# Streaming of expert weights through the four-slot ring: when the second matrix of each expert is loaded, and the semaphore counts for it

A Trainium2 kernel in raw Bass, reviewed for correctness before it was run.

## The reference

~~~python
import jax, jax.numpy as jnp
from jax import lax
import numpy as np
D_MODEL = 2048
BATCH = 1
SEQ = 256
DEPTH = 1
DEC_BATCH = 8
DEC_SEQ = 4
PAST_LEN = 2048
PAGE_SIZE = 128
D_MIX = D_MODEL
D_CONV = D_MIX // 2
D_POOL = D_MIX - D_CONV
CONV_HEADS = 8
CONV_WIDTH = 31
POOL_WINDOWS = (2, 4, 8, 16)
N_POOL_GROUPS = len(POOL_WINDOWS)
POOL_GROUP_DIM = D_POOL // N_POOL_GROUPS
POOL_MAX_W = max(POOL_WINDOWS)
N_EXPERT_GROUPS = 4
EXPERTS_PER_GROUP = 8
N_EXPERTS = N_EXPERT_GROUPS * EXPERTS_PER_GROUP
TOP_K_IN_GROUP = 2
D_EXPERT = 512
PROJ_COLS = 2 * D_CONV + D_POOL
EPS = 1e-6
kernel_name = "hymba_conv_pool_hiermoe_step"
def rmsnorm(x, g):
    xf = x.astype(jnp.float32)
    y = xf * lax.rsqrt(jnp.mean(xf * xf, axis=-1, keepdims=True) + EPS)
    return (y * g.astype(jnp.float32)).astype(x.dtype)
def layernorm(x, g, b):
    xf = x.astype(jnp.float32)
    mu = jnp.mean(xf, axis=-1, keepdims=True)
    var = jnp.mean(jnp.square(xf - mu), axis=-1, keepdims=True)
    y = (xf - mu) * lax.rsqrt(var + EPS)
    return (y * g.astype(jnp.float32) + b.astype(jnp.float32)).astype(x.dtype)
def conv_mixer(v, gate, buf, w_dw, b_dw, ln_g, ln_b):
    a = v * jax.nn.sigmoid(gate)
    ext = jnp.concatenate([buf.astype(a.dtype), a], axis=1)
    y = lax.conv_general_dilated(
        ext, w_dw[:, None, :], window_strides=(1,), padding='VALID',
        dimension_numbers=('NWC', 'WIO', 'NWC'), feature_group_count=D_CONV)
    y = layernorm(y + b_dw, ln_g, ln_b)
    return jax.nn.silu(y), ext[:, -(CONV_WIDTH - 1):]
def pool_mixer(u, buf, pos0, w_pool, pool_scale):
    B, T, _ = u.shape
    P = POOL_MAX_W - 1
    ext = jnp.concatenate([buf.astype(u.dtype), u], axis=1)
    c = jnp.cumsum(ext.astype(jnp.float32), axis=1)
    c = jnp.pad(c, ((0, 0), (1, 0), (0, 0)))
    pos = pos0 + jnp.arange(T, dtype=jnp.float32)
    means = []
    for g, w in enumerate(POOL_WINDOWS):
        sl = slice(g * POOL_GROUP_DIM, (g + 1) * POOL_GROUP_DIM)
        s = c[:, P + 1:P + 1 + T, sl] - c[:, P + 1 - w:P + 1 - w + T, sl]
        cnt = jnp.minimum(pos + 1.0, float(w))
        means.append(s / cnt[None, :, None])
    mean = jnp.concatenate(means, axis=-1)
    s = (mean - u.astype(jnp.float32)).astype(u.dtype)
    s = s.reshape(B, T, N_POOL_GROUPS, POOL_GROUP_DIM)
    out = jnp.einsum('btgc,gcd->btgd', s, w_pool).reshape(B, T, D_POOL) * pool_scale
    return out, ext[:, -P:]
def hier_moe(h, w_rg, b_rg, w_re, b_re, w_gate, w_up, w_down):
    B, T, D = h.shape
    hf = h.reshape(-1, D)
    N = hf.shape[0]
    glog = (hf @ w_rg).astype(jnp.float32) + b_rg.astype(jnp.float32)
    gprob = jax.nn.softmax(glog, axis=-1)
    g_sel = jnp.argmax(glog, axis=-1)
    p_g = jnp.take_along_axis(gprob, g_sel[:, None], axis=-1)
    elog = ((hf @ w_re).astype(jnp.float32) + b_re.astype(jnp.float32)).reshape(N, N_EXPERT_GROUPS, EXPERTS_PER_GROUP)
    elog_sel = jnp.take_along_axis(elog, g_sel[:, None, None], axis=1)[:, 0]
    top_v, top_i = lax.top_k(elog_sel, TOP_K_IN_GROUP)
    w_top = jax.nn.softmax(top_v, axis=-1) * p_g
    expert_id = g_sel[:, None] * EXPERTS_PER_GROUP + top_i
    gates = jnp.sum(jax.nn.one_hot(expert_id, N_EXPERTS, dtype=jnp.float32) * w_top[..., None], axis=1)
    y = jnp.zeros((N, D), jnp.float32)
    for e in range(N_EXPERTS):
        a = jax.nn.silu(hf @ w_gate[e]) * (hf @ w_up[e])
        y = y + gates[:, e:e + 1] * (a @ w_down[e]).astype(jnp.float32)
    return y.astype(h.dtype).reshape(B, T, D)
def layer(x, pos0, conv_buf, pool_buf, g_mix, w_in, w_dw, b_dw, ln_g, ln_b, w_pool, pool_scale, w_out,
          g_ffn, w_rg, b_rg, w_re, b_re, w_gate, w_up, w_down):
    h = rmsnorm(x, g_mix)
    p = h @ w_in
    v, gate, u = p[..., :D_CONV], p[..., D_CONV:2 * D_CONV], p[..., 2 * D_CONV:]
    yc, new_conv = conv_mixer(v, gate, conv_buf, w_dw, b_dw, ln_g, ln_b)
    yp, new_pool = pool_mixer(u, pool_buf, pos0, w_pool, pool_scale)
    x = x + jnp.concatenate([yc, yp], axis=-1) @ w_out
    x = x + hier_moe(rmsnorm(x, g_ffn), w_rg, b_rg, w_re, b_re, w_gate, w_up, w_down)
    return x, new_conv, new_pool
def setup_inputs(seed: int = 0) -> dict:
    key = jax.random.key(seed)
    ks = jax.random.split(key, 24)
    f = jnp.float32
    nrm = lambda k, shape, s: jax.random.normal(k, shape, f) * s
    return {
        "x_prompt": nrm(ks[0], (BATCH, SEQ, D_MODEL), 1.0),
        "x_sample": nrm(ks[1], (DEC_BATCH, DEC_SEQ, D_MODEL), 1.0),
        "state_conv": nrm(ks[2], (DEPTH, DEC_BATCH, CONV_WIDTH - 1, D_CONV), 0.5),
        "state_pool": nrm(ks[3], (DEPTH, DEC_BATCH, POOL_MAX_W - 1, D_POOL), 1.0),
        "g_mix": 1.0 + nrm(ks[4], (DEPTH, D_MODEL), 0.02),
        "w_in": nrm(ks[5], (DEPTH, D_MODEL, PROJ_COLS), D_MODEL ** -0.5),
        "w_dw": nrm(ks[6], (DEPTH, CONV_WIDTH, D_CONV), CONV_WIDTH ** -0.5),
        "b_dw": nrm(ks[7], (DEPTH, D_CONV), 0.02),
        "ln_g": 1.0 + nrm(ks[8], (DEPTH, D_CONV), 0.02),
        "ln_b": nrm(ks[9], (DEPTH, D_CONV), 0.02),
        "w_pool": nrm(ks[10], (DEPTH, N_POOL_GROUPS, POOL_GROUP_DIM, POOL_GROUP_DIM), POOL_GROUP_DIM ** -0.5),
        "pool_scale": 1.0 + nrm(ks[11], (DEPTH, D_POOL), 0.1),
        "w_out": nrm(ks[12], (DEPTH, D_MIX, D_MODEL), 0.5 * D_MIX ** -0.5),
        "g_ffn": 1.0 + nrm(ks[13], (DEPTH, D_MODEL), 0.02),
        "w_rg": nrm(ks[14], (DEPTH, D_MODEL, N_EXPERT_GROUPS), D_MODEL ** -0.5),
        "b_rg": nrm(ks[15], (DEPTH, N_EXPERT_GROUPS), 0.01),
        "w_re": nrm(ks[16], (DEPTH, D_MODEL, N_EXPERTS), D_MODEL ** -0.5),
        "b_re": nrm(ks[17], (DEPTH, N_EXPERTS), 0.01),
        "w_gate": nrm(ks[18], (DEPTH, N_EXPERTS, D_MODEL, D_EXPERT), D_MODEL ** -0.5),
        "w_up": nrm(ks[19], (DEPTH, N_EXPERTS, D_MODEL, D_EXPERT), D_MODEL ** -0.5),
        "w_down": nrm(ks[20], (DEPTH, N_EXPERTS, D_EXPERT, D_MODEL), D_EXPERT ** -0.5),
        "g_final": 1.0 + nrm(ks[21], (D_MODEL,), 0.02),
    }
def reference(x_prompt, x_sample, state_conv, state_pool, g_mix, w_in, w_dw, b_dw, ln_g, ln_b, w_pool,
              pool_scale, w_out, g_ffn, w_rg, b_rg, w_re, b_re, w_gate, w_up, w_down, g_final):
    xp, xs = x_prompt, x_sample
    conv_p, conv_s, pool_p, pool_s = [], [], [], []
    for l in range(DEPTH):
        wl = (g_mix[l], w_in[l], w_dw[l], b_dw[l], ln_g[l], ln_b[l], w_pool[l], pool_scale[l], w_out[l],
              g_ffn[l], w_rg[l], b_rg[l], w_re[l], b_re[l], w_gate[l], w_up[l], w_down[l])
        zc = jnp.zeros((xp.shape[0], CONV_WIDTH - 1, D_CONV), xp.dtype)
        zp = jnp.zeros((xp.shape[0], POOL_MAX_W - 1, D_POOL), xp.dtype)
        xp, ncp, npp = layer(xp, 0, zc, zp, *wl)
        xs, ncs, nps = layer(xs, PAST_LEN, state_conv[l], state_pool[l], *wl)
        conv_p.append(ncp); conv_s.append(ncs); pool_p.append(npp); pool_s.append(nps)
    y_prompt = rmsnorm(xp, g_final)
    y_sample = rmsnorm(xs, g_final)
    return (y_prompt, y_sample, jnp.stack(conv_p), jnp.stack(conv_s), jnp.stack(pool_p), jnp.stack(pool_s))
_drawn_inputs = setup_inputs
def setup_inputs(seed=0):
    import zlib
    import numpy as np
    out = dict(_drawn_inputs(seed))
    spreads = {}
    factors = {'ln_g': 3.552, 'b_rg': 68.228, 'g_final': 21.127, 'ln_b': 10.268, 'b_re': 6.452}
    for name, (base, spread) in spreads.items():
        noise = np.random.default_rng([zlib.crc32(name.encode()), seed]).standard_normal(out[name].shape)
        drawn = base * np.exp(spread * noise) if base else spread * noise
        out[name] = __import__('jax').numpy.asarray(drawn.astype(out[name].dtype))
    for name, factor in factors.items():
        out[name] = (out[name] * factor).astype(out[name].dtype)
    return out
~~~

## The kernel before

This version passed the check below.

Parts that the change does not touch are left out, as marked.

~~~python
import concourse.bass as bass
from concourse import mybir
from contextlib import ExitStack
F32 = mybir.dt.float32
I32 = mybir.dt.int32
ALU = mybir.AluOpType
ACT = mybir.ActivationFunctionType
AXX = mybir.AxisListType.X
P = 128
D = 2048
KT = D // P
SEQ, NSEQ, SLEN = 256, 8, 4
NS = NSEQ * SLEN
NTOK = SEQ + NS
TS = (128, 128, 32)
T0 = (0, 128, 256)
TT = len(TS)
LANDING = (2, 0, 1)
assert sum(TS) == NTOK and T0[2] == SEQ and TS[2] == NS
QC = D // 4
CT = 8
DC = CT * P
W, HC = 31, 30
PERC = 2 * W + 4
HP = 15
AEXT = HC + NTOK
ULINE = HP + SEQ + NSEQ * (HP + SLEN)
SM0 = HP + SEQ
NE, NG, EG = 32, 4, 8
FE = 512
NR = NG + NE
EPS = 1e-6
BIG = 1e30
BLK = 64
CAP = 64
OVP = (2 * NTOK // CAP + 1) // 2
PAIRS = NE // 2
NBLK = 2 * (PAIRS + OVP)
PAD = 4096
AWAKE_START = (7, 0, 0)
HISTB = (4, 6, 7, 5, 4, 6)
ROWB = (2, 3, 4, 0, 1)
SELB = (0, 1, 7, 0)
PARTB = ((0, 1, 6, 7), (4, 5, 2, 3))
GU_WORDS = KT * 2 * FE
SLOT = KT * FE
GATE_SLOT, UP_SLOT, DOWN_SLOT = (0, 0, 2, 1), (1, 3, 3, 2), (2, 1, 0, 3)
GATE_FILL, UP_FILL, DOWN_FILL = (1, 2, 2, 3), (1, 1, 2, 3), (1, 2, 3, 3)
EARLY_FILLS = (2, 2, 4, 2)
HEAD, TAIL = 4, 4
ROUNDS = (NE - HEAD - TAIL) // 4
WD_WORDS = (FE // P) * D
O_HT = 0
O_UL = O_HT + KT * NTOK
O_HIST = O_UL + CT * ULINE
O_ST = O_HIST + CT * NSEQ * HC
O_PROW = O_ST + CT * NTOK
O_AW = O_PROW + DC
O_HW = O_AW + 2 * AEXT
O_ACC = O_HW + 2 * NSEQ * (HC + SLEN)
O_VW = O_ACC + 2 * NTOK
O_SG = O_VW + 2 * NTOK
assert O_SG + 2 * NTOK <= GU_WORDS and CT * NTOK <= GU_WORDS - O_AW
O_MIX = GU_WORDS
O_WDR = O_MIX + CT * NTOK
O_WS = O_HIST
assert 4 * ULINE <= CT * NSEQ * HC
O_YC = O_MIX + KT * NTOK
O_AK = O_YC + CT * NTOK
AK = HC + NS
UK = HP + NS
O_UK = O_AK + CT * AK
assert 3 * TT * P <= 4 * NTOK and 4 * TT * NBLK <= KT * NR and D // 2 <= 4 * NTOK
assert D <= CT * NTOK and O_YC <= GU_WORDS + 3 * D
assert O_UK + CT * UK <= GU_WORDS + WD_WORDS
WSLOT = KT * 2 * P
class Chain:
    def __init__(self, engine, sem):
        self.engine, self.sem, self.base, self.n = engine, sem, 0, 0
    def step(self, ins):
        ins.then_inc(self.sem, 1)
        self.n += 1
    def link(self, ins):
        self.step(ins)
        self.engine.wait_ge(self.sem, self.base + self.n)
    def loop(self, i, per):
        self.start, self.per = self.base + self.n, per
        self.base, self.n = self.start + i * per, 0
    def end(self, times):
        assert self.n == self.per, (self.n, self.per)
        self.base, self.n = self.start + times * self.per, 0
def hybrid_decoder_step(nc, x_prompt, x_sample, state_conv, state_pool, g_mix, w_in, w_dw, b_dw, ln_g, ln_b,
                        w_pool, pool_scale, w_out, g_ffn, w_rg, b_rg, w_re, b_re, w_gate, w_up, w_down,
                        g_final, y_prompt, y_sample, conv_p, conv_s, pool_p, pool_s):
    ctx = ExitStack()
    with ctx:
        def sb(name, shape, dt=F32):
            return ctx.enter_context(nc.sbuf_tensor(name, shape, dt))
        def sem(name):
            return ctx.enter_context(nc.semaphore(name))
        yexp_dram = nc.dram_tensor("expert_rows", [NTOK * 4, D // 2], F32).ap()
        arena = sb("arena", [P, 4 * SLOT])
        x1r = sb("x1r", [P, TT, D])
        xT = sb("xT", [P, KT * NTOK])
        ysb = sb("ysb", [P, 2, 2 * FE])
        x1w = sb("x1w", [P, 4 * NTOK])
        wr = sb("wr", [P, KT * NR])
        ident = sb("ident", [P, P])
        ones = sb("ones", [P, P])
        earlier = sb("earlier", [P, P])
        pv = sb("pv", [64, P])
        pvT = sb("pvT", [P, 64])
        gfp = sb("gfp", [P, KT])
        wdT = sb("wdT", [P, CT * 32])
        wdw = sb("wdw", [P, 2, 32])
        rcol = sb("rcol", [P, 16])
        lns = sb("lns", [P, 4 * NTOK])
        wslot = sb("wslot", [P, NBLK])
# ... lines 119 to 179 left out
        ps = [ctx.enter_context(nc.psum_tensor(f"bank{b}", [P, 512], F32)) for b in range(8)]
# ... lines 181 to 206 left out
        ring = words(arena, 0, 4 * SLOT).rearrange("p (r w) -> p r w", r=4)
        wgu = [ring[:, g:u + 1:u - g, :].rearrange("p g (k f) -> p g k f", k=KT) for g, u in zip(GATE_SLOT, UP_SLOT)]
        wdn = [ring[:, r, :] for r in DOWN_SLOT]
        wgu_first = words(xT, D, D).rearrange("p (g k f) -> p g k f", g=2, k=2)
        wsl = [words(arena, 3 * SLOT + a * WSLOT, WSLOT).rearrange("p (k c) -> p k c", k=KT) for a in range(2)]
# ... lines 212 to 248 left out
        gate_in = [[sem(f"gate_in{s}{c}") for c in range(4)] for s in range(2)]
        up_in = [sem(f"up_in{c}") for c in range(4)]
        down_in = [sem(f"down_in{s}") for s in range(2)]
        ring_in = [sem(f"ring_in{r}") for r in range(4)]
        half31_in = [sem(f"half31_in{h}") for h in range(2)]
        st_out = sem("st_out")
# ... lines 255 to 298 left out
        xgT_mm = sem("xgT_mm")
        gu_used = sem("gu_used")
        at_mm = sem("at_mm")
        wd_used = sem("wd_used")
# ... lines 303 to 371 left out
        COL = 2 * P
        @block.sync
        def _(sp):
# ... lines 375 to 377 left out
            sp.dma_start(wsl[0][:, 0:KT // 2, :], win[:, 0:KT // 2, 0:COL]).then_inc(half_in, 16)
            sp.dma_start(wsl[0][:, KT // 2:KT, :], win[:, KT // 2:KT, 0:COL]).then_inc(slot_in[0], 16)
            sp.dma_start(wsl[1], win[:, :, DC:DC + COL]).then_inc(slot_in[1], 16)
            with sp.Fori(1, 4) as g:
                for a in range(2):
                    sp.wait_ge(vg_mm, 4 * g + 2 * a - 2)
                    sp.dma_start(wsl[a], win[:, :, bass.DynSlice(g * COL + a * DC, COL)]).then_inc(slot_in[a], 16)
            for c in range(4):
                sp.wait_ge(vg_mm if c < 2 else u_mm, 14 + 2 * c if c < 2 else 2 * c - 2)
                sp.dma_start(wsl[c % 2], win[:, :, 2 * DC + (3 - c) * COL:2 * DC + (4 - c) * COL]).then_inc(slot_in[c % 2], 16)
            sp.wait_ge(u_mm, 6)
            sp.dma_start(wsl[0][:, 0:CT, :], wpool).then_inc(slot_in[0], 16)
            def gate_part(e, m, k0, k1, done, src=wgate, slot=GATE_SLOT):
                w = src[:, bass.DynSlice(e, 1), k0:k1, :].rearrange("p o k f -> p (o k f)")
                sp.dma_start(ring[:, slot[m], k0 * FE:k1 * FE], w).then_inc(done, 16)
            def up_part(e, m, k0, k1, done):
                gate_part(e, m, k0, k1, done, wup, UP_SLOT)
            def load_first(e):
                for g, src in ((0, wgate), (1, wup)):
                    w = src[:, bass.DynSlice(e, 1), 0:2, :].rearrange("p o k f -> p (o k f)")
                    sp.dma_start(wgu_first[:, g, :, :].rearrange("p k f -> p (k f)"), w).then_inc(first_in, 16)
            def down_part(e, m, q, done):
                w = wdown[:, bass.DynSlice(e, 1), q // 2, q % 2, :].rearrange("p o d -> p (o d)")
                sp.dma_start(wdn[m][:, q * D:(q + 1) * D], w).then_inc(done, 16)
            def down_half(e, m, h, done):
                w = wdown[:, bass.DynSlice(e, 1), h, :, :].rearrange("p o j d -> p (o j d)")
                sp.dma_start(wdn[m][:, 2 * h * D:2 * (h + 1) * D], w).then_inc(done, 16)
            def down_whole(e, m, done):
                w = wdown[:, bass.DynSlice(e, 1), :, :, :].rearrange("p o h j d -> p (o h) (j d)")
                sp.dma_start(wdn[m].rearrange("p (h w) -> p h w", h=2), w).then_inc(done, 16)
            for c in range(8):
                if c == 0:
                    sp.wait_ge(u_mm, CT)
                elif c == 1:
                    sp.wait_ge(wp_mm, CT)
                else:
                    sp.wait_ge(o_mm, 2 * c - 2)
                sp.dma_start(wsl[(c + 1) % 2], wout[:, :, c * COL:(c + 1) * COL]).then_inc(slot_in[(c + 1) % 2], 16)
                if c == 1:
                    sp.wait_ge(st_out, 16 * 4)
                    sp.wait_ge(old_out, 16 * 2)
                if c in (1, 3):
                    gate_part(0, 0, 4 * (c - 1), 4 * (c + 1), ring_in[0])
                if c in (4, 5):
                    up_part(0, 0, 8 * (c - 4), 8 * (c - 3), ring_in[1])
                if c == 6:
                    sp.wait_ge(mix_ready, CT)
                    down_part(0, 0, 3, ring_in[2])
            sp.wait_ge(o_mm, KT - 2)
            up_part(1, 1, 8, KT, ring_in[3])
            sp.wait_ge(o_mm, KT)
            for q in range(3):
                down_part(0, 0, q, ring_in[2])
            up_part(1, 1, 2, 8, ring_in[3])
            sp.wait_ge(row_mm, 4 * TT)
            load_first(1)
            for c in range(4):
                sp.wait_ge(gu_used, c + 1)
                gate_part(1, 1, max(2, 4 * c), 4 * c + 4, gate_in[1][c])
                down_part(1, 1, c, down_in[1])
            for e in (2, 3):
                for c in range(4):
                    sp.wait_ge(wd_used, 4 * (e - 2) + c + 1)
                    gate_part(e, e, 4 * c, 4 * c + 4, gate_in[e % 2][c])
                for c in range(4):
                    sp.wait_ge(gu_used, 4 * (e - 1) + c + 1)
                    up_part(e, e, 4 * c, 4 * c + 4, up_in[c])
                    down_part(e, e, c, down_in[e % 2])
            def weights(e, m):
                first, second = (up_part, gate_part) if m == 1 else (gate_part, up_part)
                slots = (UP_SLOT[m], GATE_SLOT[m]) if m == 1 else (GATE_SLOT[m], UP_SLOT[m])
                sp.wait_ge(wd_used, 4 * e - 4)
                first(e, m, 0, KT, ring_in[slots[0]])
                sp.wait_ge(gu_used, 4 * e)
                second(e, m, 0, KT, ring_in[slots[1]])
                down_whole(e, m, ring_in[DOWN_SLOT[m]])
            with sp.Fori(0, ROUNDS) as j:
                for m in range(4):
                    weights(HEAD + 4 * j + m, m)
            for m in range(2):
                weights(NE - TAIL + m, m)
            for e in (NE - 2, NE - 1):
                m = e % 4
                for c in range(4):
                    sp.wait_ge(wd_used, 4 * (e - 2) + c + 1)
                    gate_part(e, m, 4 * c, 4 * c + 4, gate_in[e % 2][c])
                for c in range(4):
                    sp.wait_ge(gu_used, 4 * (e - 1) + c + 1)
                    up_part(e, m, 4 * c, 4 * c + 4, up_in[c])
                if e == NE - 2:
                    down_whole(e, m, ring_in[DOWN_SLOT[m]])
                else:
                    for h in range(2):
                        down_half(e, m, h, half31_in[h])
            sp.wait_ge(over_ready, 1)
            n_over = sp.value_load(eid_i[0:1, 2 * OVP:2 * OVP + 1], min_val=0, max_val=2 * OVP)
            with sp.If(n_over > 0):
                sp.wait_ge(x1n_ready, 2)
                with sp.Fori(0, OVP) as j:
                    for s in range(2):
                        e = sp.value_load(eid_i[0:1, bass.DynSlice(2 * j + s, 1)], min_val=0, max_val=NE - 1)
                        sp.wait_ge(gu_used, 4 * (NE + 2 * j + s))
                        sp.wait_ge(wd_used, 4 * (NE + 2 * j + s))
                        gate_part(e, s, 0, KT, first_in)
                        up_part(e, s, 0, KT, first_in)
                        down_whole(e, s, first_in)
                    for s in range(2):
                        sp.wait_ge(y_out[s], 16 * (PAIRS + j) + 16 - 16 * s)
                        sp.sem_inc(scattered, 1)
            by_token = yexp_dram.rearrange("(t c) d -> t (c d)", c=4)
            sp.wait_ge(zero_out, 16)
            for s in range(2):
                sp.wait_ge(y_out[s], 16 * (PAIRS - s))
            sp.wait_ge(gu_used, 4 * (NE - 1) + 2)
            for t in range(2):
                for c in range(2):
                    sp.dma_start(yg[:, t, c, :], by_token[T0[t]:T0[t] + P, c * D:(c + 1) * D]).then_inc(yg_in[t][c], 16)
            sp.wait_ge(gu_used, 4 * NE)
            for c in range(2):
                for q in range(4):
                    d0 = c * D + q * QC
                    sp.dma_start(yq[NS * q:NS * (q + 1), c, :], by_token[SEQ:NTOK, d0:d0 + QC]).then_inc(yq_in[c], 16)
            sp.dma_start(gfin, g_final[None, :].to_broadcast([P, D])).then_inc(gfin_in, 16)
            for q in range(4):
                sp.dma_start(gfq[NS * q:NS * (q + 1), :], g_final[None, q * QC:(q + 1) * QC].to_broadcast([NS, QC])).then_inc(gfin_in, 16)
            sp.wait_ge(out_ready, 1)
            sp.dma_start(y_prompt[0, 0:P, :], yg[:, 0, 0, :]).then_inc(fin_out, 16)
            sample_rows = y_sample.rearrange("b t d -> (b t) d")
            sp.wait_ge(out_ready, 2)
            for q in range(4):
                sp.dma_start(sample_rows[:, q * QC:(q + 1) * QC], yq[NS * q:NS * (q + 1), 0, :]).then_inc(fin_out, 16)
            sp.wait_ge(fin_out, 16 * 7)
        @block.tensor
        def _(pe):
            def stay_awake(n, bank=1):
                for _ in range(n):
                    pe.matmul(ps[bank][:, 0:P], ones[:, :], ones[:, :], start=True, stop=True)
            pe.wait_ge(const_ready, 2)
            for i, t in enumerate(LANDING):
                stay_awake(AWAKE_START[i], 6)
                if i == TT - 1:
                    pe.wait_ge(pv_in, 16 * 6)
                    pe.transpose(ps[7][:, 0:64], pv[:, :], ident[0:64, 0:64]).then_inc(pvT_mm, 1)
                pe.wait_ge(x_in[t], 16)
                n = TS[t]
# ... lines 523 to 577 left out
            for cc in range(2):
                values_unscaled(cc, scale_rows if cc else None).then_inc(vg_mm, 1)
            taps_and_states()
            pe.wait_ge(slot_in[1], 16)
            for cc in range(2):
                dense(2 + cc, 1, cc, hT, each=hT_ready if cc == 0 else None).then_inc(vg_mm, 1)
            pe.wait_ge(v_evac, 2)
            with pe.Fori(1, 4) as g:
# ... lines 586 to 596 left out
            def pool_inputs(m):
                c, r = m % 2, m // 2
                pe.wait_ge(slot_in[c], 16 * (5 + r))
                if r == 0:
                    pe.wait_ge(v_evac if c == 0 else g_evac, CT)
                else:
                    pe.wait_ge(u_evac[c], 2)
                for cc in range(2):
                    if m == 3 and cc == 1:
                        pe.wait_ge(sq_ready, 1)
                        channel_sum(5, sqw[:, 0:2, :]).then_inc(sumsq_mm, 1)
                    dense(2 * c + cc, c, cc, hT, between=sum_of_channels if m == 2 and cc == 1 else None).then_inc(u_mm, 1)
            def sum_of_channels():
                pe.wait_ge(sum_ready, 1)
# ... lines 611 to 677 left out
            for n in range(KT):
                a = 1 - n % 4 // 2
                if n % 2 == 0:
                    pe.wait_ge(slot_in[a], 16 * (n // 4) + (16 * 7 if a else 16 * 8))
                if n >= 2:
                    pe.wait_ge(x1_ready[n % 2], n // 2)
                if n == 0:
                    pe.wait_ge(st_ready, 4)
                    pe.wait_ge(wrs_ready, 1)
                    pe.matmul(ps[5][:, 0:NTOK], zero[:, :], mixT[:, 0, :], start=True, stop=False)
                elif n > 1:
                    dense(n % 2, a, n % 2, mixT, between=first_squares if n == KT - 1 else None).then_inc(o_mm, 1)
                if n >= 2 and n % 2 == 0:
                    router(n // 2 - 1)
            token_rows(0)
            router(KT // 2 - 1).then_inc(router_mm, 1)
            pe.wait_ge(x1_squared, KT // 2 + 1)
            square_sums((sq_pair[1][:, 1, :],))
            pe.matmul(ps[7][:, 0:TT], zero[:, :], ones[:, 0:TT], start=False, stop=True).then_inc(norm_mm, 1)
            token_rows(1)
            pe.wait_ge(both_ready, 1)
            pe.wait_ge(logT_ready, 1)
            for t in range(TT):
                last = pe.matmul(ps[6][0:TS[t], t * NR:(t + 1) * NR], logT[:, T0[t]:T0[t] + TS[t]], both[0:BLK + NR, :], start=True, stop=True)
            last.then_inc(logit_mm, 1)
            for i in range(2, 6):
                token_rows(i)
            def ranks(bank, at, n, picks):
                pe.matmul(ps[bank][:, at:at + TT * n], earlier[:, :], picks, start=True, stop=False)
                for b in range(TT - 1):
                    last = pe.matmul(ps[bank][:, at + (b + 1) * n:at + TT * n].rearrange("p (t e) -> p t e", e=n), ones[:, :],
                                     picks[:, b:b + 1, :].to_broadcast([P, TT - 1 - b, n]), start=False, stop=(b == TT - 2))
                return last
            pe.wait_ge(first_pick, 1)
            ranks(7, 0, 2, picked[:, :, :]).then_inc(first_rank_mm, 1)
            for i in range(6, 4 * TT):
                token_rows(i)
            def all_ranks():
                pe.wait_ge(pick_ready, 1)
                ranks(6, 0, NE, rc[:, :, :]).then_inc(rank_mm, 1)
                for b in range(TT):
                    last = pe.matmul(ps[5][:, 0:NE], ones[0:TS[b], :], rc[0:TS[b], b, :], start=(b == 0), stop=(b == TT - 1))
                last.then_inc(rank_mm, 1)
            pe.wait_ge(row_evac, 4 * TT)
            pe.wait_ge(rest_zero, 2)
            def select(m, b):
                if b == 0:
                    if isinstance(m, int) and m == 0:
                        pe.wait_ge(first_hot, 1)
                    else:
                        pe.wait_ge(hot_ready, m)
                if b == 3:
                    pe.wait_ge(xgT_ready, 4 * m + 1)
                for k in range(4 * b, 4 * b + 4):
                    for t in range(TT):
                        last = pe.matmul(ps[SELB[b]][:, (k % 4) * P:(k % 4 + 1) * P], x1r[:, t, k * P:(k + 1) * P], hot[:, t, :],
                                         start=(t == 0), stop=(t == TT - 1))
                last.then_inc(xgT_mm, 1)
            def rows_by_gate_up(s, m, k0, k1, first=False):
                for k in range(k0, k1):
                    w = wgu_first[:, :, k, :] if first and k < 2 else wgu[m][:, :, k, :]
                    for h in range(2):
                        mm = pe.matmul(ps[4 + s][BLK * h:BLK * (h + 1), :], xgT[:, k, BLK * s:BLK * (s + 1)],
                                       w[:, :, 256 * h:256 * (h + 1)], start=(k == 0), stop=(k == KT - 1))
                return mm
            def early_gate_up(e, c):
                if e == 0:
                    if c == 0:
                        pe.wait_ge(ring_in[0], 32)
                        pe.wait_ge(ring_in[1], 32)
                    return
                if e == 1:
                    if c == 0:
                        pe.wait_ge(first_in, 32)
                        pe.wait_ge(ring_in[3], 32)
                else:
                    pe.wait_ge(up_in[c], 16 * (e - 1 if e < HEAD else e - NE + 5))
                pe.wait_ge(gate_in[e % 2][c], 16 * (e // 2 + (e % 2) if e < HEAD else e - NE + 4))
            def early_down(e, q):
                if q == 0:
                    if e == 0:
                        pe.wait_ge(ring_in[2], 64)
                    else:
                        pe.wait_ge(down_in[e % 2], 64 * (e // 2 + e % 2))
            def ring_gate_up(m, rounds):
                pe.wait_ge(ring_in[GATE_SLOT[m]], 16 * (3 * rounds + GATE_FILL[m] + EARLY_FILLS[GATE_SLOT[m]]))
                pe.wait_ge(ring_in[UP_SLOT[m]], 16 * (3 * rounds + UP_FILL[m] + EARLY_FILLS[UP_SLOT[m]]))
            def ring_down(m, rounds):
                pe.wait_ge(ring_in[DOWN_SLOT[m]], 16 * (3 * rounds + DOWN_FILL[m] + EARLY_FILLS[DOWN_SLOT[m]]))
            def pair(i, m0, rounds=None, first=False, ahead=True, last=False, over=None):
                for s in range(2):
                    n, m = 2 * i + s, m0 + s
                    for c in range(4):
                        if first and s == 0:
                            for b in ((0, 1), (), (2, 3), ())[c]:
                                select(0, b)
                            if c == 0:
                                all_ranks()
                        if s == 0:
                            pe.wait_ge(xgT_ready, 4 * i + c + 1)
                        if over is not None:
                            if c == 0:
                                pe.wait_ge(first_in, 48 * (2 * over + s + 1) + 32)
                        elif last or rounds is None:
                            early_gate_up(n, c)
                        elif c == 0:
                            ring_gate_up(m, rounds)
                        rows_by_gate_up(s, m, 4 * c, 4 * c + 4, first and s == 1).then_inc(gu_used, 1)
                    if first and s == 1:
                        pe.wait_ge(dst_ready, 2)
                    if ahead:
                        for b in ((0,), (1, 2, 3))[s] if first else (2 * s, 2 * s + 1):
                            select(i + 1, b)
                    if last and s == 0:
                        pe.wait_ge(last_ready, 1)
                        for t in range(TT):
                            ins = pe.transpose(ps[7][:, T0[t]:T0[t] + TS[t]], last_hot[0][0:TS[t], t, :], ident[0:TS[t], 0:TS[t]])
                        ins.then_inc(last_mm, 1)
                    pe.wait_ge(a_ready, n + 1)
                    for j in range(2):
                        mm = pe.transpose(ps[6][:, j * P:(j + 1) * P], a_sb[:, j * P:(j + 1) * P], ident[:, :])
                    mm.then_inc(at_mm, 1)
                    pe.wait_ge(aT_ready, n + 1)
                    def down(q, col):
                        half, j = q // 2, q % 2
                        for h in range(2):
                            mm = pe.matmul(ps[2 + col][BLK * h:BLK * (h + 1), :],
                                           aT[:, j * P + BLK * half:j * P + BLK * (half + 1)],
                                           wdn[m][:, q * D + 1024 * h + 512 * col:q * D + 1024 * h + 512 * (col + 1)],
                                           start=(q == 0), stop=(q == 3))
                        return mm
                    if last and s == 1:
                        for col in range(2):
                            for q in range(4):
                                if col == 0 and q % 2 == 0:
                                    pe.wait_ge(half31_in[q // 2], 16)
                                mm = down(q, col)
                                if col == 1:
                                    mm.then_inc(wd_used, 1)
                                elif q == 3:
                                    mm.then_inc(last_down, 1)
                    else:
                        for q in range(4):
                            if over is None and rounds is None:
                                early_down(n, q)
                            elif over is None and q == 0:
                                ring_down(m, rounds)
                            down(q, 0)
                            down(q, 1).then_inc(wd_used, 1)
                    if first and s == 0:
                        pe.wait_ge(oh_ready, 1)
                        for c in range(2 * TT):
                            mm = pe.matmul(ps[7][:, 0:2 * NBLK].rearrange("p (v s) -> p v s", v=2), ohw[0:TS[c % TT], c, :],
                                           tables[0:TS[c % TT], :, c, :], start=(c == 0), stop=(c == 2 * TT - 1))
                        mm.then_inc(tab_mm, 1)
            pair(0, 0, first=True)
            pair(1, 2)
            with pe.Fori(0, ROUNDS) as j:
                for r in range(2):
                    pair(HEAD // 2 + 2 * j + r, 2 * r, rounds=j)
            pair(PAIRS - 2, 0, rounds=ROUNDS)
            pe.wait_ge(over_ready, 1)
            n_over = pe.value_load(eid_i[0:1, 2 * OVP:2 * OVP + 1], min_val=0, max_val=2 * OVP)
            pair(PAIRS - 1, 2, rounds=ROUNDS, ahead=False, last=True)
            with pe.If(n_over > 0):
                with pe.Fori(0, OVP) as j:
                    for b in range(4):
                        select(PAIRS + j, b)
                    pair(PAIRS + j, 0, ahead=False, over=j)
                pe.wait_ge(y1_ready, NE + 2 * OVP)
            pe.wait_ge(lastT_ready, 1)
            for t in range(2):
                if t == 1:
                    pe.wait_ge(act_over, 1)
                for m in range(2):
                    pe.wait_ge((y0_ready, y1_ready)[m], NE)
                    for h in range(2):
# ... lines 855 to 870 left out
        def _(act):
# ... lines 872 to 983 left out
            def residual_in_order():
                for t in range(2):
                    act.copy(x1n[:, t, :].rearrange("r (p k) -> r p k", k=KT), x1p[:, t, :, :]).then_inc(x1n_ready, 1)
            def pair(i, first=False, last=False):
                for s in range(2):
                    n = 2 * i + s
                    if last and s == 1:
                        residual_in_order()
                    else:
                        act.wait_ge(ysb_free[s], i + 1)
                    act.wait_ge(gu_used, 4 * n + 4)
                    act.activation(sl_sb[:, :], ps[4 + s][:, 0:256], ACT.Silu).then_inc(sl_ready, 1)
                    act.wait_ge(at_mm, n + 1)
                    act.copy(aT[:, :], ps[6][:, 0:256]).then_inc(aT_ready, 1)
                    if first and s == 0:
                        act.wait_ge(dst_ready, 2)
                    if last and s == 1:
# ... lines 1001 to 1004 left out
                        act.activation(ylast[:, 512:1024], ps[3][:, :], ACT.Copy, scale=dyn(wslot, n, 1)).then_inc(y1_ready, 1)
                    else:
                        act.wait_ge(wd_used, 4 * n + 4)
                        act.activation(ysb[:, s, 0:512], ps[2][:, :], ACT.Copy, scale=dyn(wslot, n, 1)).then_inc(y0_ready, 1)
            pair(0, first=True)
            with act.Fori(1, PAIRS - 1) as i:
                pair(i)
# ... lines 1012 to 1022 left out
            for t in range(2):
                for c, to in ((0, ss), (1, ssp)):
                    act.wait_ge(part_added, 4 * t + 4 if c else 4 * t + 3)
                    act.activation(yg[:, t, 1, c * (D // 2):(c + 1) * (D // 2)], yg[:, t, 0, c * (D // 2):(c + 1) * (D // 2)],
                                   ACT.Square, accum_out=to[:, t:t + 1]).then_inc(act_chain, 1)
# ... lines 1028 to 1037 left out
        def _(dve):
# ... lines 1039 to 1077 left out
            with dve.Fori(0, 4) as g:
# ... lines 1079 to 1084 left out
                for w in range(W):
                    for cc in range(2):
                        src, dst = aw[:, cc, w:w + SEQ], acc[:, cc, 0:SEQ]
                        fin = dyn(arena, O_YC + (2 * g + cc) * NTOK, SEQ)
                        if w == 0:
                            ins = dve.tensor_scalar(dst, src, wdw[:, cc, 0:1], wdw[:, cc, W:W + 1], ALU.mult, ALU.add)
                        else:
                            dve.wait_ge(conv_chain, PERC * g + 2 * w + cc - 1)
                            ins = dve.scalar_tensor_tensor(out=(fin if w == W - 1 else dst), in0=src, scalar=wdw[:, cc, w:w + 1],
                                                           in1=dst, op0=ALU.mult, op1=ALU.add)
                        ins.then_inc(conv_chain, 1)
# ... lines 1096 to 1124 left out
            def add_squares(n):
                dve.wait_ge(x1_squared, n + 1)
                if n == 1:
                    dve.tensor_tensor(sq_sum, sq_pair[0], sq_pair[1], ALU.add).then_inc(sq_added, 2)
                else:
                    dve.wait_ge(sq_added, n)
                    dve.tensor_tensor(sq_sum, sq_sum, sq_pair[n % 2], ALU.add).then_inc(sq_added, 1)
# ... lines 1132 to 1165 left out
            iota32 = iof[:, None, 0:NE].to_broadcast([P, TT, NE])
            def first(onehot, values, top, tmp, n, iota, mark=ALU.is_equal):
                link(dve.tensor_tensor(tmp, values, over(top, n), ALU.is_equal))
                link(dve.scalar_tensor_tensor(out=tmp, in0=tmp, scalar=-64.0, in1=iota, op0=ALU.mult, op1=ALU.add))
                link(dve.tensor_reduce(ix[:, :, :], tmp, AXX, ALU.min))
                link(dve.scalar_tensor_tensor(out=onehot, in0=iota, scalar=-64.0, in1=over(ix[:, :, :], n), op0=ALU.add, op1=mark))
            first(r4c[:, :, :], gl, g1[:, :, :], r4d[:, :, :], NG, iota4, mark=ALU.not_equal)
            dve.wait_ge(first_rank_mm, 1)
            ch.step(dve.tensor_copy(first_rank[:, :, :].rearrange("p t e -> p (t e)"), ps[7][:, 0:2 * TT]))
# ... lines 1175 to 1183 left out
            link(dve.tensor_reduce(m1[:, :, :], sel[:, :, :], AXX, ALU.max))
            first(oh1[:, :, :], sel[:, :, :], m1[:, :, :], ra[:, :, :], NE, iota32)
            link(dve.scalar_tensor_tensor(out=sel[:, :, :].rearrange("p t e -> p (t e)"), in0=oh1[:, :, :].rearrange("p t e -> p (t e)"),
                                          scalar=-2 * BIG, in1=sel[:, :, :].rearrange("p t e -> p (t e)"), op0=ALU.mult, op1=ALU.add))
            link(dve.tensor_reduce(m2[:, :, :], sel[:, :, :], AXX, ALU.max))
            dve.tensor_tensor(dl[:, :, :], m2[:, :, :], m1[:, :, :], ALU.subtract).then_inc(act_in, 1)
            first(oh2[:, :, :], sel[:, :, :], m2[:, :, :], ra[:, :, :], NE, iota32)
            link(dve.tensor_tensor(rc[:, :, :], oh1[:, :, :], oh2[:, :, :], ALU.add))
            dve.sem_inc(pick_ready, 1)
            slots = iof[:, None, 0:P].to_broadcast([P, TT, P])
            def one_hot(m):
                dve.tensor_scalar(slot[:, :, :], slot[:, :, :], float(-P), None, ALU.add).then_inc(key_ready, 1)
                dve.wait_ge(key_ready, m)
                for c, dst in ((0, hot0), (1, hot)):
                    dve.tensor_tensor(dst, slots, slot[:, c, :][:, :, None].to_broadcast([P, TT, P]), ALU.is_equal).then_inc(hot_chain, 1)
                dve.wait_ge(hot_chain, 3 * m - 1)
                dve.tensor_tensor(hot, hot, hot0, ALU.add).then_inc(hot_chain, 1)
# ... lines 1201 to 1292 left out
            def last_one_hot():
# ... lines 1294 to 1299 left out
                link(dve.memset(lastP, 0.0))
            def pair(i, first=False, ahead=True, last=False):
                for s in range(2):
                    n = 2 * i + s
# ... lines 1304 to 1306 left out
                    dve.tensor_tensor(a_sb[:, :].rearrange("p (j f) -> p f j", j=2), sl_sb[:, :].rearrange("p (f j) -> p f j", j=2),
                                      ps[4 + s][:, 256:512].rearrange("p (f j) -> p f j", j=2), ALU.mult).then_inc(a_ready, 1)
                    if first and s == 0:
                        results_table()
                        dve.wait_ge(dst_ready, 2)
# ... lines 1312 to 1324 left out
                    if not (last and s == 1):
                        dve.wait_ge(wd_used, 4 * n + 4)
                        dve.tensor_scalar(ysb[:, s, 512:1024], ps[3][:, :], dyn(wslot, n, 1), None, ALU.mult).then_inc(y1_ready, 1)
            pair(0, first=True)
            rest_of_routing()
            with dve.Fori(1, PAIRS - 1) as i:
# ... lines 1331 to 1365 left out
        def _(pool):
# ... lines 1367 to 1451 left out
            def scatter(i, last=False, over=False):
                for s in range(2):
# ... lines 1454 to 1458 left out
                    if not (isinstance(i, int) and i == 0):
                        pool.wait_ge(y_out[s], 16 * i - 16 * (s if over else 0))
                    pool.sem_inc(ysb_free[s], 1)
                    if isinstance(i, int) and i == 0:
# ... lines 1463 to 1482 left out
_INS = ["x_prompt", "x_sample", "state_conv", "state_pool", "g_mix", "w_in", "w_dw", "b_dw", "ln_g", "ln_b", "w_pool",
        "pool_scale", "w_out", "g_ffn", "w_rg", "b_rg", "w_re", "b_re", "w_gate", "w_up", "w_down", "g_final"]
_OUTS = [(1, SEQ, D), (NSEQ, SLEN, D), (1, 1, HC, DC), (1, NSEQ, HC, DC), (1, 1, HP, DC), (1, NSEQ, HP, DC)]
def kernel(**inputs):
# ... lines 1487 to 1492 left out
    for name in _INS:
        a = _np.ascontiguousarray(inputs[name])
        arrays[f"in_{name}_dram"] = a
        args.append(nc.dram_tensor(f"in_{name}_dram", a.shape, _mybir.dt.from_np(a.dtype), kind="ExternalInput").ap())
    for i, shape in enumerate(_OUTS):
        args.append(nc.dram_tensor(f"out_{i}_dram", shape, _mybir.dt.float32, kind="ExternalOutput").ap())
# ... lines 1499 to 1502 left out
~~~

## The change

In the steady loop, each expert's second weight matrix goes into the slot that the previous expert's gate/up matmuls are still reading. The change splits that load in two, so the first eight k-tiles can be fetched once the previous expert has finished its first two chunks, rather than all four. The tensor engine likewise waits for each half only when it reaches it, which hides more of the weight traffic. The halves are counted on the existing `up_in[0]` and `up_in[1]`, so each ring semaphore now receives two fills per round instead of three.

~~~diff
--- before.py
+++ after.py
@@ -43,10 +43,11 @@
 SELB = (0, 1, 7, 0)
 PARTB = ((0, 1, 6, 7), (4, 5, 2, 3))
 GU_WORDS = KT * 2 * FE
 SLOT = KT * FE
+LEAD_SLOT = (0, 3, 2, 1)
 GATE_SLOT, UP_SLOT, DOWN_SLOT = (0, 0, 2, 1), (1, 3, 3, 2), (2, 1, 0, 3)
-GATE_FILL, UP_FILL, DOWN_FILL = (1, 2, 2, 3), (1, 1, 2, 3), (1, 2, 3, 3)
+LEAD_FILL, DOWN_FILL, ROUND_FILLS = (1, 1, 2, 2), (1, 1, 2, 2), (2, 2, 2, 2)
 EARLY_FILLS = (2, 2, 4, 2)
 HEAD, TAIL = 4, 4
 ROUNDS = (NE - HEAD - TAIL) // 4
 WD_WORDS = (FE // P) * D
@@ -444,13 +445,13 @@
                     up_part(e, e, 4 * c, 4 * c + 4, up_in[c])
                     down_part(e, e, c, down_in[e % 2])
             def weights(e, m):
                 first, second = (up_part, gate_part) if m == 1 else (gate_part, up_part)
-                slots = (UP_SLOT[m], GATE_SLOT[m]) if m == 1 else (GATE_SLOT[m], UP_SLOT[m])
                 sp.wait_ge(wd_used, 4 * e - 4)
-                first(e, m, 0, KT, ring_in[slots[0]])
-                sp.wait_ge(gu_used, 4 * e)
-                second(e, m, 0, KT, ring_in[slots[1]])
+                first(e, m, 0, KT, ring_in[LEAD_SLOT[m]])
+                for h in range(2):
+                    sp.wait_ge(gu_used, 4 * e - 2 + 2 * h)
+                    second(e, m, 8 * h, 8 * h + 8, up_in[h])
                 down_whole(e, m, ring_in[DOWN_SLOT[m]])
             with sp.Fori(0, ROUNDS) as j:
                 for m in range(4):
                     weights(HEAD + 4 * j + m, m)
@@ -750,21 +751,24 @@
                     if c == 0:
                         pe.wait_ge(first_in, 32)
                         pe.wait_ge(ring_in[3], 32)
                 else:
-                    pe.wait_ge(up_in[c], 16 * (e - 1 if e < HEAD else e - NE + 5))
+                    pe.wait_ge(up_in[c], 16 * (e - 1 if e < HEAD or c < 2 else e - NE + 5))
                 pe.wait_ge(gate_in[e % 2][c], 16 * (e // 2 + (e % 2) if e < HEAD else e - NE + 4))
             def early_down(e, q):
                 if q == 0:
                     if e == 0:
                         pe.wait_ge(ring_in[2], 64)
                     else:
                         pe.wait_ge(down_in[e % 2], 64 * (e // 2 + e % 2))
-            def ring_gate_up(m, rounds):
-                pe.wait_ge(ring_in[GATE_SLOT[m]], 16 * (3 * rounds + GATE_FILL[m] + EARLY_FILLS[GATE_SLOT[m]]))
-                pe.wait_ge(ring_in[UP_SLOT[m]], 16 * (3 * rounds + UP_FILL[m] + EARLY_FILLS[UP_SLOT[m]]))
+            def ring_gate_up(n, m, rounds, c):
+                if c == 0:
+                    r = LEAD_SLOT[m]
+                    pe.wait_ge(ring_in[r], 16 * (ROUND_FILLS[r] * rounds + LEAD_FILL[m] + EARLY_FILLS[r]))
+                pe.wait_ge(up_in[c // 2], 16 * (n - 1))
             def ring_down(m, rounds):
-                pe.wait_ge(ring_in[DOWN_SLOT[m]], 16 * (3 * rounds + DOWN_FILL[m] + EARLY_FILLS[DOWN_SLOT[m]]))
+                r = DOWN_SLOT[m]
+                pe.wait_ge(ring_in[r], 16 * (ROUND_FILLS[r] * rounds + DOWN_FILL[m] + EARLY_FILLS[r]))
             def pair(i, m0, rounds=None, first=False, ahead=True, last=False, over=None):
                 for s in range(2):
                     n, m = 2 * i + s, m0 + s
                     for c in range(4):
@@ -779,10 +783,10 @@
                             if c == 0:
                                 pe.wait_ge(first_in, 48 * (2 * over + s + 1) + 32)
                         elif last or rounds is None:
                             early_gate_up(n, c)
-                        elif c == 0:
-                            ring_gate_up(m, rounds)
+                        elif c % 2 == 0:
+                            ring_gate_up(n, m, rounds, c)
                         rows_by_gate_up(s, m, 4 * c, 4 * c + 4, first and s == 1).then_inc(gu_used, 1)
                     if first and s == 1:
                         pe.wait_ge(dst_ready, 2)
                     if ahead:
~~~

## The check

The check is the build for the chip, then a run in the instruction-level simulator with its race detector on. The run must end, and the outputs must be finite and agree with the reference within bounds. The ways it can end:

A. it passes
B. a data race: two accesses to the same memory (SBUF, PSUM or DRAM) that nothing orders, a PSUM bank conflict among them
C. a semaphore race: a wait that different increments can meet, or an increment or clear that is not ordered with a wait and can change what the wait sees
D. deadlock or hang: instructions wait on each other for ever, whether the build finds the cycle, the simulator stops, or the run times out
E. NaN or inf turns up in an output or on the way
F. wrong values: finite, but they differ from the reference by more than the check allows
G. a read of memory that was never written or still holds another tile's data, or an access out of bounds
H. the build refuses the kernel: no space, an operand or instruction that the hardware rules do not allow, or a check of the builder such as low-precision accumulation
I. the chip stops the program with an error

## The review, before the run

**Slot reuse (data).** Lead slots are `LEAD_SLOT = (0, 3, 2, 1)`. Each one last held the down matrix of expert e-2, and `wd_used >= 4*e - 4` covers that. The second matrix goes to slots 1, 0, 3, 2 for m = 0..3, each last read as a gate or up matrix by expert e-1.
- Half h=0 writes k 0..7 after `gu_used >= 4e-2`, when chunks 0 and 1 of e-1 are done.
- Half h=1 writes k 8..15 after `4e`.
- `down_whole` follows the `4e` wait, and its slots 2, 1, 0, 3 are free by then.

Gate and up use the same k-major layout, so the halves line up. Safe.

**Ring counts.** Two fills per round and slot:
- ring 0: lead m=0, then down m=2
- ring 1: down m=1, then lead m=3
- ring 2: down m=0, then lead m=2
- ring 3: lead m=1, then down m=3

`LEAD_FILL` and `DOWN_FILL` agree with this. As a tail check, expert 30's down waits ring 0 at 16*(12+2+2) = 256. The fills are 2 early + 12 in rounds + lead 28 + down 30 = 16 transfers, which matches. Each refill follows a consumed wait on the previous fill. Safe.

**`up_in` totals.** Experts 2 and 3 bring `up_in[0..3]` to 32. Experts 4..29 add 16 each to `up_in[0]` and `up_in[1]`, so after expert n they hold 16*(n-1), as `ring_gate_up` expects. For experts 30 and 31, c<2 gives 16*(e-1) and c>=2 gives 48 and 64. The arithmetic is right.

**Two transfers in flight on one `up_in`.** A correct total is not enough. The Trainium skill's page "DMA: Bandwidth & Descriptors" says a DMA posts its 16 as partial increments, and that two DMAs in flight on one semaphore can satisfy a wait meant for the first. So where a wait counts the earlier transfer without the next, as on `up_in`, the earlier transfer must be known complete before the next is issued.
- Steady loop, h=0: issue at `4e-2` follows e-1's c=0 wait on `up_in[0]`. Closed.
- Steady loop, h=1: issue at `4e` follows e-1's c=2 wait on `up_in[1]`. Closed.
- Entry, e=4: expert 3 waits `up_in[0]` and `up_in[1]` at c=0 and c=1, before 14 and 16. Closed.
- Exit, e=30, c=0: `gu_used >= 117` follows expert 29's c=0 wait on `up_in[0]`. Closed.
- Exit, e=30, c=1: `sp.wait_ge(gu_used, 4 * (e - 1) + c + 1)` is 118, so only chunks 0 and 1 of expert 29 are finished. Expert 29 waits for `up_in[1]` only at c=2, through `pe.wait_ge(up_in[c // 2], 16 * (n - 1))`, value 448. Nothing here is closed.

At the e=30, c=1 point, expert 29's h=1 transfer (432 to 448, issued at `gu_used >= 116`) may still be in flight. SP then issues expert 30's c=1 transfer on the same `up_in[1]`. The intervening waits are `wd_used` 113..116 for expert 28's down and `gu_used` 117; neither implies that h=1 landed. Being on the same SP queue does not order completion either.

PE's wait for 448 can therefore be met partly by expert 30's increments while k 8..15 of expert 29's gate is incomplete. The old kernel had no such overlap, because `up_in` was idle from expert 3 to expert 30. The path runs every time.

**Deadlock.** Every PE wait names a transfer that SP issues before the `gu_used` or `wd_used` it blocks on. Expert 29's h=1 needs only 116. No cycle.

**Overflow path.** It uses `first_in` only. Unchanged.

**Shapes and numerics.** The same matmuls run in the same order, and `8 * h, 8 * h + 8` covers KT=16. No new operands or allocations.

**Least trusted place:** `up_in[1]` where the two-half loop hands over to the four-chunk tail at experts 29 and 30. It would be reported as a semaphore race. A pass is possible only if the detector treats the two SP transfers as ordered.

A 18%, B 6%, C 69%, D 2%, E 0.5%, F 2%, G 1%, H 1%, I 0.5%

Forecast: C.

## The result

The version failed with a semaphore race.

~~~text
SemaphoreRace: SP (I-303) increments semaphore 123:up_in1 from 448 to 464 and is not ordered after PE (I-2264)'s wait for it >= 448, which can be met by SP (I-290) (incremented it to 448) and also by this update: on hardware the wait may pass after either.
~~~

## The repair

A later version passed the same check. Against the failing version:

~~~diff
--- before.py
+++ after.py
@@ -457,19 +457,19 @@
                     weights(HEAD + 4 * j + m, m)
             for m in range(2):
                 weights(NE - TAIL + m, m)
             for e in (NE - 2, NE - 1):
                 m = e % 4
                 for c in range(4):
                     sp.wait_ge(wd_used, 4 * (e - 2) + c + 1)
                     gate_part(e, m, 4 * c, 4 * c + 4, gate_in[e % 2][c])
                 for c in range(4):
-                    sp.wait_ge(gu_used, 4 * (e - 1) + c + 1)
+                    sp.wait_ge(gu_used, 4 * (e - 1) + (3 if c == 1 else c + 1))
                     up_part(e, m, 4 * c, 4 * c + 4, up_in[c])
                 if e == NE - 2:
                     down_whole(e, m, ring_in[DOWN_SLOT[m]])
                 else:
                     for h in range(2):
                         down_half(e, m, h, half31_in[h])
             sp.wait_ge(over_ready, 1)
             n_over = sp.value_load(eid_i[0:1, 2 * OVP:2 * OVP + 1], min_val=0, max_val=2 * OVP)
             with sp.If(n_over > 0):
~~~

## Why

**The fault.** Two transfers on `up_in[1]` can be in flight together where the two-half loop meets the four-piece tail. The change put the second matrix of experts 4 to 29 on `up_in[0]` and `up_in[1]`. These were idle over that span before. It left the issue condition of the tail, `sp.wait_ge(gu_used, 4 * (e - 1) + c + 1)`, as it was.

**The numbers.**
- `up_in[1]` stands at 32 after experts 2 and 3. Experts 4 to 29 are 26 halves of 16, which makes 448.
- The last of these is expert 29's h=1 half. It is issued after `gu_used >= 4*29 = 116`. For m=1 it is k 8..15 of the gate matrix, in slot 0.
- PE waits for that half with `pe.wait_ge(up_in[c // 2], 16 * (n - 1))`. With n=29 and c=2 the value is 448, the one in the message.
- SP next issues expert 29's down matrix, then expert 30's four gate pieces behind `wd_used` 113 to 116, then up piece 0 behind `gu_used` 117. Up piece 1 follows behind `gu_used` 4*29+1+1 = 118. It raises `up_in[1]` from 448 to 464.

Counting these SP instructions as printed, with each wait and each DMA as one, piece 1 is 13 after the h=1 half. That is the distance from I-290 to I-303.

**Why nothing orders them.** PE increments `gu_used` to 118 after chunk 1 of expert 29. The wait for 448 stands before chunk 2. SP may therefore pass 118 while PE has not yet reached or met that wait. The `wd_used` waits concern expert 28's down matmuls, which PE runs before any chunk of expert 29. So the wait for 448 can be met with the help of I-303, as the message says.

The mismatch is one of granularity. In the two-half loop `up_in[1]` is consumed at chunk 2. The tail assumes that `up_in[c]` is consumed at chunk c.

**The repair.** One line changed. For c = 1 the threshold becomes `4 * (e - 1) + 3`, which is 119 for expert 30. PE reaches 119 only after chunk 2 of expert 29, hence after its wait for 448 has passed. I-303 cannot have been issued by then, so only I-290 can have brought the count to 448.

This is a cure. The first transfer is known to have landed before the second starts, and the check was not bypassed. The later version passed, so no other race of this kind was found in it.

The same line also moves expert 31's piece 1 from 122 to 123. That was not needed. Expert 30 waits for `up_in[1]` at c=1, in `early_gate_up`, before `gu_used` reaches 122. Limiting the later threshold to e = NE-2 should suffice (not run).

**Not settled.** The run does not show whether any weight was actually read early, nor what the later issue of that piece costs in time.

## On a chip

It could do harm on a chip: the Trainium skill's page "DMA: Bandwidth & Descriptors" says a DMA's 16 arrives as separate per-engine increments, and that two DMAs in flight on one semaphore can satisfy a wait before the first has landed. By the code, PE would then multiply with part of k 8..15 of slot 0 still holding expert 28's gate matrix, giving finite wrong values and no error. Several megabytes of other transfers are issued between the two, so some engines would have to run far ahead of others; no run shown says how often that happens.

## The review in hindsight

The review was right and named the exact place. The deciding step was to go beyond the totals, which are correct, and to ask for each refill of `up_in` whether the previous one was known complete. It set 118, "so only chunks 0 and 1 of expert 29 are finished", against PE's wait for 448 at c=2. The message repeats the 448 and names the later update to 464; it does not mention 118.

Its exit list is short by a few entries. It checks pieces 0 and 1 of expert 30 and does not list expert 31, nor pieces 2 and 3 of expert 30. They come out safe. For expert 31's pieces, expert 30 consumes each `up_in[c]` at its chunk c, before `gu_used` reaches 121 + c; for expert 30's pieces 2 and 3, `up_in[2]` and `up_in[3]` had been idle since expert 3.

## What to carry to other kernels

When a semaphore is given to a new stretch of transfers, check the hand-over at both ends of the stretch as well as the totals. Before each new DMA on a semaphore where some wait is meant for the previous one without it, find the consumer's wait for the previous one and check that the issuer's own wait cannot be met before that wait has passed, or that the issuer has itself waited for the previous one. If the two stretches consume the semaphore at different chunks, check the issue threshold of the later one against the earlier one's consumption point, even where the buffer itself is free sooner; a threshold that comes before it can leave two transfers in flight on one semaphore, unless the earlier one is otherwise known complete before the later one is issued.
